# Transformer block with stick-breaking and latent attention, output projections and feed-forward

A Trainium2 kernel in Tile, and a series of changes to it. Each change is traced through the code, then its result is given.

The kernel runs a block over 1024 tokens: stick-breaking attention, latent (MLA) attention, output projections with group norms, and a feed-forward part. Float32 values are split into F32R high and low halves, and `mm3` multiplies them with three matmuls into one PSUM bank. `run_units` overlaps the softmax of the next unit with `weighted_sum` of the present one. Side work such as `project`, `embed`, the output projections and `ffn_up` is written as generators that `Fill` advances between the steps of the units. Tiles come from tagged pools with a fixed number of slots, intermediates pass through DRAM tiles such as `o_dram` and `e_dram`, and the framework derives the waits from the accesses.

## The inputs

The reference program's inputs, by name, type and shape:

~~~text
x: float32 [1, 1024, 1024]
p: float32 [1, 1, 1024, 256]
positions: int32 [1, 1024]
w_in: float32 [1, 1024, 1952]
g_pre_mix: float32 [1, 1024]
g_q_lat: float32 [1, 256]
w_q_up: float32 [1, 256, 768]
g_kv_lat: float32 [1, 128]
w_kv_up: float32 [1, 128, 1024]
g_grp_sb: float32 [1, 512]
g_grp_mla: float32 [1, 512]
w_o: float32 [1, 1024, 1024]
g_post_mix: float32 [1, 1024]
g_pre_ffn: float32 [1, 1024]
w_up: float32 [1, 1024, 5632]
conv_w: float32 [1, 3, 5632]
conv_b: float32 [1, 5632]
w_down: float32 [1, 2816, 1024]
g_post_ffn: float32 [1, 1024]
w_ple: float32 [1, 256, 1024]
g_ple_gate: float32 [1, 1024]
w_ple_gate: float32 [1, 1024, 1024]
b_ple_gate: float32 [1, 1024]
g_post_ple: float32 [1, 1024]
~~~

## The kernel

This version passes the check below. Parts that the changes do not touch are left out, as marked.

~~~python
import math
from contextlib import ExitStack
import concourse.bass as bass
import concourse.tile as tile
from concourse import mybir
from concourse.masks import make_identity
from concourse._compat import with_exitstack
F32 = mybir.dt.float32
F32R = mybir.dt.float32r
I32 = mybir.dt.int32
AF = mybir.ActivationFunctionType
ALU = mybir.AluOpType
AX = mybir.AxisListType
BF16 = mybir.dt.bfloat16
PSUM = bass.MemoryType.PSUM
P = 128
S = 1024
D = 1024
NT = 8
NK = 8
H = 512
HD = 64
DFF = 2816
NCH = DFF // P
EPS = 1e-6
NEG = -1.0e30
QL = 256
KVL = 128
ROPE = 32
LAT = QL + KVL + ROPE
QW = 96
MLA_SCALE = 96.0 ** -0.5
SB_RATE = 0.75
ML_RATE = (1.0, 0.9)
WO_RATE = (1.0, 1.5)
AHEAD = 1.0
EMBED_END = False
LATER = (500, 0, 0, 2000)
@with_exitstack
def tile_hybrid_block(ctx: ExitStack, tc: tile.TileContext, a: dict, out: bass.AP):
    nc = tc.nc
    act, dve, pool, pe, sp = nc.scalar, nc.vector, nc.gpsimd, nc.tensor, nc.sync
    const = ctx.enter_context(tc.tile_pool(name="const", bufs=1))
    stage = ctx.enter_context(tc.tile_pool(name="stage", bufs=1))
    dram = ctx.enter_context(tc.tile_pool(name="dram", bufs=1, space=bass.MemoryType.DRAM))
    o_dram = dram.tile([8, P, S], F32, name="o_dram")
    x1_dram = dram.tile([NT, P, D], F32, name="x1_dram")
    e_dram = dram.tile([NT, P, D], F32, name="e_dram")
    lat_dram = dram.tile([P, NT, LAT], F32, name="lat_dram")
    q_dram = dram.tile([4, P, NT, 2 * QW], F32, name="q_dram")
    k_dram = dram.tile([4, P, S], F32, name="k_dram")
    kr_dram = dram.tile([ROPE, S], F32, name="kr_dram")
    v_dram = dram.tile([P, NT, H], F32, name="v_dram")
    ident = const.tile([P, P], F32, name="ident")
    make_identity(nc, ident)
    ident_r = const.tile([P, P], F32R, name="ident_r")
    ones_r = const.tile([P, 2], F32R, name="ones_r")
    mask_sb = const.tile([P, P], F32R, name="mask_sb")
    mask_ml = const.tile([P, P], F32R, name="mask_ml")
    one_f = const.tile([P, 2], F32, name="one_f")
    dve.memset(one_f, 1.0)
    dve.tensor_copy(ident_r, ident)
    dve.tensor_copy(ones_r, one_f)
    def load_const(name, shape, dt=F32):
        t = const.tile(shape, dt, name="c_" + name)
        pool.dma_start(t, a[name])
        return t
    uid = [0]
    def nm(s):
        uid[0] += 1
        return f"{s}_{uid[0]}"
    def split(h, l, src, gain=None, on_pool=False):
        if gain is None:
            act.copy(h, src)
            (pool if on_pool else dve).tensor_tensor(l, src, h, ALU.subtract)
        else:
            act.activation(h, src, AF.Copy, scale=gain)
            dve.scalar_tensor_tensor(l, src, gain, h, ALU.mult, ALU.subtract)
    def load_w(src, width=512):
        w = stage.tile([P, 512], F32, tag="ws", name=nm("ws"), bufs=3)
        dst = w[:, :width]
        if len(src.shape) == 3:
            dst = dst.rearrange("p (a b) -> p a b", a=src.shape[1])
        sp.dma_start(dst, src)
        return w
    def split_w(src, width=512, gain=None, on_pool=False, where=None):
        w = load_w(src, width)
        wh = (where or stage).tile([P, 512], F32R, tag="wh", name=nm("wh"), bufs=4)
        wl = (where or stage).tile([P, 512], F32R, tag="wl", name=nm("wl"), bufs=4)
        split(wh[:, :width], wl[:, :width], w[:, :width], gain, on_pool)
        return wh, wl
    def mm3(ps, lh, ll, rh, rl, start, stop):
        pe.matmul(ps, lh, rh, start=start, stop=False)
        pe.matmul(ps, lh, rl, start=False, stop=False)
        pe.matmul(ps, ll, rh, start=False, stop=stop)
    def rstd_dve(small, ssq, count, n, tag, bufs=None):
        m = small.tile([P, n], F32, tag=tag + "m", name=nm(tag), bufs=bufs)
        y = small.tile([P, n], I32, tag=tag + "r", name=nm(tag), bufs=bufs)
        t = small.tile([P, n], F32, tag=tag + "t", name=nm(tag), bufs=bufs)
# ... lines 100 to 111 left out
    def rotate(p_, x1, x2, cs, sn, shape):
        t = [p_.tile([P] + shape, F32, tag=f"rt{i}", name=nm("rt")) for i in range(2)]
        dve.tensor_tensor(t[0], x1, sn, ALU.mult)
        dve.tensor_tensor(t[1], x2, sn, ALU.mult)
        dve.tensor_tensor(x1, x1, cs, ALU.mult)
        dve.tensor_tensor(x2, x2, cs, ALU.mult)
        dve.tensor_tensor(x1, x1, t[1], ALU.subtract)
        dve.tensor_tensor(x2, x2, t[0], ALU.add)
    cos_t = const.tile([P, NT, 16], F32, name="cos_t")
    sin_t = const.tile([P, NT, 16], F32, name="sin_t")
    class Fill:
        def __init__(self):
            self.gens = []
            self.credit = 0.0
            self.free = True
            self.added = self.done = 0
        def add(self, g, later=0):
            self.gens.append((g, later))
            self.added += 1
            return self.added
        def through(self, n):
            while self.done < n and self.gens:
                self.one()
        def one(self):
# ... lines 136 to 146 left out
            tc.cur_priority -= later
        def step(self, amount=1.0):
            self.credit = self.credit + amount if self.gens else 0.0
            while self.credit >= 1.0 and self.gens:
                self.credit -= 1.0
                self.one()
        def settle(self):
            while self.gens and not self.free:
                self.one()
            self.credit = 0.0
        def drain(self):
            while self.gens:
                self.one()
            self.credit = 0.0
# ... lines 161 to 163 left out
    def bank():
        return now["bank"]()
    def tmp(dt=F32):
        return now["tmp"](dt)
    big_a = ctx.enter_context(tc.tile_pool(name="big_a", bufs=2, reuse_waits="tile"))
    sb_scope = ExitStack()
    scope_b = ExitStack()
    big_b = scope_b.enter_context(tc.tile_pool(name="big_b", bufs=2, reuse_waits="tile"))
    ata = sb_scope.enter_context(tc.tile_pool(name="attn_a", bufs=1, side="right",
                                              reuse_waits="tile"))
    hTh = [p_.tile([P, 4, S], F32R, tag="b", name=nm("hTh")) for p_ in (big_a, big_b)]
    hTl = [p_.tile([P, 4, S], F32R, tag="b", name=nm("hTl")) for p_ in (big_a, big_b)]
    def sb_tiles(c):
        t4 = lambda tag: ata.tile([P, S], F32R, tag=tag, name=nm(tag), bufs=3)
        ka, kb = t4("ka"), t4("kb")
        kl = t4("ka" if c % 2 == 0 else "kb")
        vt = [ata.tile([P, NT, P], F32R, tag="v", name=nm("v"), bufs=3) for _ in range(2)]
        return {"k": (ka, kb), "kl": kl, "v": vt}
    def w_in_block(ci, k4):
        return a["w_in"][ci, :, k4 * 4:k4 * 4 + 4, :]
    def project(ci, consume, ths=(0, 1), ws=None):
        ws = ws or [split_w(w_in_block(ci, k4)) for k4 in range(2)]
        for th in ths:
            ps = bank()
            for k in range(NK):
                wh, wl = ws[k // 4]
                cs = slice((k % 4) * P, (k % 4) * P + P)
                sl = slice(th * H, th * H + H)
                mm3(ps, wh[:, cs], wl[:, cs], hTh[k // 4][:, k % 4, sl],
                    hTl[k // 4][:, k % 4, sl], k == 0, k == NK - 1)
                if k % 2 == 1 and k < NK - 1:
                    yield
            consume(th, ps)
            yield
    hs = (slice(0, HD), slice(HD, P))
    def to_q(tiles):
        def consume(th, ps):
            if th == 0:
                tiles["q"] = (tile4("qa", 2), tile4("qb", 2))
            sl = slice(th * H, th * H + H)
            for e in range(2):
                q = tiles["q"][e]
                split(q[hs[e], sl], q[hs[1 - e], sl], ps[hs[e], :])
        return consume
    def to_k(tiles):
        def consume(th, ps):
            sl = slice(th * H, th * H + H)
            for e in range(2):
                k = tiles["k"][e]
                split(k[hs[e], sl], tiles["kl"][hs[e], sl], ps[hs[e], :])
                pool.tensor_copy(k[hs[1 - e], sl], k[hs[e], sl])
        return consume
    def to_v(tiles):
        def consume(th, ps):
            vr = ata.tile([P, H], F32, tag="vt", name=nm("vt"), bufs=2)
            act.copy(vr, ps)
            p2 = bank()
            for j in range(4):
                pe.transpose(p2[:, j * P:(j + 1) * P], vr[:, j * P:(j + 1) * P], ident)
            pv = p2.rearrange("p (j e d) -> p j e d", j=4, e=2)
            js = slice(th * 4, th * 4 + 4)
            for e in range(2):
                vt = tiles["v"][e]
                split(vt[:, js, 0:HD], vt[:, js, HD:2 * HD], pv[:, :, e, :])
        return consume
    pairs = [sb_tiles(0)]
    with tc.tile_pool(name="pre", bufs=1) as pre, \
            tc.tile_pool(name="prep", bufs=8, space=PSUM, reuse_waits="tile") as prep:
        def pbank(tag, bufs):
            return prep.tile([P, H], F32, tag=tag, name=nm("pm"), bufs=bufs)
        now["bank"] = lambda: pbank("mm", 5)
        xs = []
        def load_x(ts):
            for t in ts:
                xt = pre.tile([P, D], F32, tag="xt", name=nm("xt"), bufs=6)
                sp.dma_start(xt, a["x"][t * P:(t + 1) * P, :])
                xs.append(xt)
# ... lines 241 to 244 left out
        posi = pre.tile([P, NT], I32, name="posi")
        pool.dma_start(posi, a["positions"])
        invf = pre.tile([P, 16], F32, name="invf")
# ... lines 248 to 253 left out
        halo = const.tile([P, 2 * NCH, 2], F32, name="halo")
        for op_, dst in ((ALU.is_gt, mask_sb), (ALU.is_ge, mask_ml)):
            mf = pre.tile([P, P], F32, name=nm("mf"))
# ... lines 257 to 260 left out
        def normed(th):
            ssq = pre.tile([P, 4], F32, tag="ssq", name=nm("ssq"), bufs=2)
            for t in range(4):
                junk = pre.tile([P, D], BF16, tag="junk", name=nm("junk"), bufs=1)
# ... lines 265 to 277 left out
        def split_of(w):
            wh = stage.tile([P, 512], F32R, tag="wh", name=nm("wh"), bufs=4)
            wl = stage.tile([P, 512], F32R, tag="wl", name=nm("wl"), bufs=4)
            split(wh, wl, w)
            return wh, wl
        posf = pre.tile([P, NT], F32, name="posf")
        ang = pre.tile([P, NT, 16], F32, name="ang")
        MAGIC = 12582912.0
# ... lines 286 to 294 left out
        def rotary():
# ... lines 296 to 298 left out
            for dst, off in ((sin_t, 0.0), (cos_t, 0.25)):
                kk = pre.tile([P, NT, 16], F32, tag="kk", name=nm("kk"), bufs=1)
                rr = pre.tile([P, NT, 16], F32, tag="rr", name=nm("rr"), bufs=1)
# ... lines 302 to 312 left out
        wlh = pre.tile([P, NK, LAT], F32R, name="wlh")
        wll = pre.tile([P, NK, LAT], F32R, name="wll")
        lat = pre.tile([P, NT, LAT], F32, name="lat")
        def latents(th):
            ts = slice(th * 4, th * 4 + 4)
            lss = pre.tile([P, 4, 2], F32, tag="lss", name=nm("lss"), bufs=2)
            for j in range(4):
# ... lines 320 to 326 left out
                j2 = pre.tile([P, QL], BF16, tag="j2", name=nm("j2"), bufs=1)
# ... lines 328 to 359 left out
        for _ in project(4, to_k(pairs[0]), (1,), kws):
            pass
        for _ in project(8, to_v(pairs[0]), (1,), vws):
            pass
    atb = sb_scope.enter_context(tc.tile_pool(name="attn_b", bufs=1, side="right",
                                              reuse_waits="tile"))
    def tile4(tag, bufs):
        return atb.tile([P, S], F32R, tag=tag, name=nm(tag), bufs=bufs)
    def pieces(n):
        return [(0, n)] if n <= H else [(0, n // 2), (n // 2, n)]
    def masked(dst, mask):
        pe.matmul(dst[:, -P:], ident_r, mask, start=False, stop=True)
    def weighted_sum(u, p_, ptr, pav, rate):
        g, w, v = u["g"], u["w"], u["v"]
        av = pav.tile([P, H], F32, tag="av", name=nm("av"))
        last = 4 * g + 3
        def transposed(j):
            tr = one_bank(ptr, "tr")
            for i in range(max(4 * g, j), last + 1):
                c = (i - 4 * g) * P
                pe.transpose(tr[:, c:c + P], w[i][:, j * P:(j + 1) * P], ident)
            return tr
        nxt = transposed(0)
        for j in range(last + 1):
            lo = max(0, j - 4 * g) * P
            tr = nxt
            th = p_.tile([P, H], F32R, tag="th", name=nm("th"), bufs=2)
            tl = p_.tile([P, H], F32R, tag="tl", name=nm("tl"), bufs=2)
            split(th[:, lo:], tl[:, lo:], tr[:, lo:])
            if j < last:
                nxt = transposed(j + 1)
            prepare.step()
            fill.step(rate)
            pe.matmul(av[:, lo:], v(j), th[:, lo:], start=j == 0, stop=False)
            pe.matmul(av[:, lo:], v(j), tl[:, lo:], start=False, stop=j == last)
            yield
        t_ = p_.tile([HD, H], F32, tag="tl", name=nm("tmp"), bufs=2)
        act.copy(t_, av[HD:, :])
        if "rs" not in u:
            dve.tensor_tensor(u["o"], av[:HD, :], t_, ALU.add)
            return
        rb = one_bank(ptr, "tr")
        for i in range(4):
            for m, r in enumerate(u["rs"]):
                pe.matmul(rb[:HD, i * P:(i + 1) * P], r[:, i:i + 1].to_broadcast([P, HD]), ident_r,
                          start=m == 0, stop=m == 1)
        dve.tensor_tensor(t_, av[:HD, :], t_, ALU.add)
        dve.tensor_tensor(u["o"], t_, rb[:HD, :], ALU.mult)
    def run_units(units, softmax, p_, ptr, pav, rates):
        def start(u):
            u["pre"](u)
            return softmax(u)
        for _ in start(units[0]):
            pass
        for n, u in enumerate(units):
            nxt = start(units[n + 1]) if n + 1 < len(units) else iter(())
            per = 4.0 / (4 * u["g"] + 4) * AHEAD
            credit = 0.0
            for _ in weighted_sum(u, p_, ptr, pav, rates[u["g"]]):
                credit += per
                while credit >= 1.0:
                    credit -= 1.0
                    next(nxt, None)
            for _ in nxt:
                pass
            if u.get("post"):
                u["post"](u)
    def psum(name, bufs, side="left"):
        cm = tc.tile_pool(name=name, bufs=bufs, space=PSUM, side=side, reuse_waits="tile")
        return cm, cm.__enter__()
    def one_bank(pool_, tag):
        return pool_.tile([P, H], F32, tag=tag, name=nm(tag))
    def cycle(makers):
        n = [0]
        def make():
            n[0] += 1
            return makers[(n[0] - 1) % len(makers)]()
        return make
    ptr = ctx.enter_context(tc.tile_pool(name="ptr", bufs=2, space=PSUM, reuse_waits="tile"))
    pav = ctx.enter_context(tc.tile_pool(name="pav", bufs=1, space=PSUM, reuse_waits="tile"))
    ppj = ctx.enter_context(tc.tile_pool(name="ppj", bufs=1, space=PSUM, reuse_waits="tile"))
    x_cm, px = psum("px", 2)
    y_cm, py = psum("py", 2, "right")
    if True:
        now["bank"] = cycle([lambda: one_bank(ppj, "pj")] + [lambda: one_bank(px, "pj")] * 2)
        now["tmp"] = lambda dt: atb.tile([P, H], dt, tag="lt", name=nm("lt"), bufs=4)
        def latent_t(j, th, lh, ll):
            src = tmp().rearrange("p (t c) -> p t c", t=4)
            sp.dma_start(src, lat_dram[:, th * 4:th * 4 + 4, j * P:(j + 1) * P])
            ps = bank()
            for t in range(4):
                pe.transpose(ps[:, t * P:(t + 1) * P], src[:, t], ident)
            split(lh, ll, ps)
        def mla_prepare(kv_only):
            if kv_only:
# ... lines 455 to 461 left out
                for th in range(2):
                    z = atb.tile([P, 2, H], F32R, tag="kc", name=nm("lkv"), bufs=2)
# ... lines 464 to 498 left out
            for th in range(2):
                ls = lq[th]
                for t in range(4):
                    qt = atb.tile([P, 8, QW], F32, tag="qt", name=nm("qt"), bufs=2)
# ... lines 503 to 518 left out
        def embed():
            pt = big_a.tile([P, NT, 256], F32, tag="b", name="pt")
            sp.dma_start(pt, a["p"].rearrange("(t p) d -> p t d", p=P))
            phl = big_a.tile([P, 2, 2, 2, H], F32R, tag="b", name="phl")
            wple = [[split_w(a["w_ple"][k * P:(k + 1) * P, i * 512:(i + 1) * 512])
                     for k in range(2)] for i in range(2)]
            for th in range(2):
                for j in range(2):
                    ps = bank()
                    for t in range(4):
                        pe.transpose(ps[:, t * P:(t + 1) * P],
                                     pt[:, th * 4 + t, j * P:(j + 1) * P], ident)
                    split(phl[:, th, 0, j], phl[:, th, 1, j], ps)
                    yield True
                ph, pl = phl[:, th, 0], phl[:, th, 1]
                for t in range(4):
                    tk = slice(t * P, t * P + P)
                    for i in range(2):
                        ps = bank()
                        for k in range(2):
                            mm3(ps, ph[:, k, tk], pl[:, k, tk], wple[i][k][0], wple[i][k][1],
                                k == 0, k == 1)
                        es = tmp()
                        act.copy(es, ps)
                        pool.dma_start(e_dram[th * 4 + t, :, i * 512:(i + 1) * 512], es)
                        yield True
        lead = [project(0, to_q(pairs[0])), mla_prepare(True)]
        while lead:
            for z in list(lead):
                if next(z, 0) == 0:
                    lead.remove(z)
        for _ in mla_prepare(False):
            pass
        kcs = []
        for i in range(2):
            kc = atb.tile([P, S + 1], F32, tag="kc", name=f"kc{i}", bufs=2)
# ... lines 555 to 557 left out
        def sb_softmax(u):
            rows = hs[u["e"]]
            g, w = u["g"], u["w"]
            z = u["tiles"]
            q, k, kl = z["q"][u["e"]], z["k"][u["e"]], z["kl"]
            for i in range(4 * g, 4 * g + 4):
# ... lines 564 to 567 left out
                for c0, c1 in pieces(n):
                    sc = one_bank(py, "sc")[:, :c1 - c0]
                    pe.matmul(sc, q[:, qs], k[:, c0:c1], start=True, stop=False)
                    pe.matmul(sc, q[rows, qs], kl[rows, c0:c1], start=False, stop=c1 < n)
                    if c1 == n:
                        masked(sc, mask_sb)
                    act.activation(kc[:, S - n + c0:S - n + c1], sc, AF.Sigmoid, scale=-0.125)
                    act.activation(w[i][:, c0:c1], sc, AF.Sigmoid, scale=0.125)
                rev = kc[:, S - n:S][:, ::-1]
                dve.tensor_tensor_scan(rev, rev, one_f[:, 0:1].to_broadcast([P, n]), 1.0,
                                       ALU.mult, ALU.mult)
                dve.tensor_tensor(w[i], w[i], kc[:, S - n + 1:S + 1], ALU.mult)
                fill.step(SB_RATE)
                yield
        units = []
        def sb_pre(u):
            c, g, e = u["c"], u["g"], u["e"]
            if e == 0 and g == 0:
                if c < 3 or EMBED_END:
                    fill.drain()
                sb_pre.o = atb.tile([P, S], F32, tag="o", name=nm("o"), bufs=2)
                if c < 3:
                    z = sb_tiles(c + 1)
                    pairs.append(z)
                    for ci, f_ in ((c + 1, to_q), (c + 5, to_k), (c + 9, to_v)):
                        fill.add(project(ci, f_(z)), LATER[0])
                else:
                    fill.add(embed(), LATER[0])
            u["tiles"] = pairs[c]
            u["v"] = lambda j: pairs[c]["v"][e][:, j, :]
            u["out"] = sb_pre.o
            u["o"] = sb_pre.o[hs[e], g * H:(g + 1) * H]
            u["w"] = {i: atb.tile([P, (i + 1) * P], F32, tag=f"w{i}", name=nm(f"w{i}"))
                      for i in range(4 * g, 4 * g + 4)}
        for c in range(4):
            for e in range(2):
                for g in range(2):
                    units.append({"c": c, "e": e, "g": g, "pre": sb_pre})
            units[-1]["post"] = lambda u: pool.dma_start(o_dram[u["c"]], u["out"])
        run_units(units, sb_softmax, atb, ptr, pav, (SB_RATE, SB_RATE))
        fill.settle()
    scope_b.close()
    x_cm.__exit__(None, None, None)
    mq_cm = tc.tile_pool(name="mla_q", bufs=1, reuse_waits="tile")
    mq = mq_cm.__enter__()
    x_cm, px = psum("px2", 1)
    now["bank"] = lambda: one_bank(ppj, "pj")
    sb_scope.close()
    shared = tc.tile_pool(name="shared", bufs=1, side="right", reuse_waits="tile")
    sh = shared.__enter__()
    def gain_row(name):
        t = sh.tile([P, D], F32, tag="gb", name=nm(name), bufs=2)
        sp.dma_start(t, a[name].to_broadcast([P, D]))
        return t
    def halves(p_):
        return [p_.tile([P, NK, H], F32R, tag="b", name=nm("bh")) for _ in range(2)]
    def group_ssq(src, sq, s, ps):
        act.activation(sq, src, AF.Square)
        dve.tensor_reduce(s[0], sq.rearrange("p c t -> p t c"), AX.X, ALU.add)
        split(s[1], s[2], s[0])
        pe.matmul(ps[:, :2], s[1], ones_r, start=True, stop=False)
        pe.matmul(ps[:, :2], s[2], ones_r, start=False, stop=True)
    def o_tile(c0, t):
        src = tmp().rearrange("p (c t) -> p c t", c=4)
        sp.dma_start(src, o_dram[c0:c0 + 4, :, t * P:(t + 1) * P].rearrange("c p t -> p c t"))
        return src
    def group_rstd(c0, ts):
        n = len(ts)
        ssm = sh.tile([P, n], F32, tag=f"ssm{n}", name=nm("ssm"))
        for j, t in enumerate(ts):
            src = o_tile(c0, t)
            sq = tmp().rearrange("p (c t) -> p c t", c=4)
            s_ = [sh.tile([P, P], dt, tag=f"s{i}", name=nm("s"))
                  for i, dt in enumerate((F32, F32R, F32R))]
            ps = bank()
            group_ssq(src, sq, s_, ps)
            dve.tensor_copy(ssm[:, j:j + 1], ps[:, 0:1])
            yield True
        return rstd_dve(sh, ssm, 512, n, f"rg{n}")
    def group_product(c0, ts, consume):
        for dh in range(2):
            ds_ = slice(dh * 512, dh * 512 + 512)
            wo = [split_w(a["w_o"][(c0 + c) * P:(c0 + c + 1) * P, ds_], 512,
                          g_grp[:, c0 + c:c0 + c + 1], where=now.get("wo")) for c in range(4)]
            yield True
            for j, t in enumerate(ts):
                src = o_tile(c0, t)
                oh = tmp(F32R).rearrange("p (c t) -> p c t", c=4)
                ol = tmp(F32R).rearrange("p (c t) -> p c t", c=4)
                act.copy(oh, src)
                pool.tensor_tensor(ol, src, oh, ALU.subtract)
                yield True
                ps = bank()
                for c in range(4):
                    pe.matmul(ps, oh[:, c], wo[c][0], start=c == 0, stop=False)
                    pe.matmul(ps, oh[:, c], wo[c][1], start=False, stop=False)
                yield
                for c in range(4):
                    pe.matmul(ps, ol[:, c], wo[c][0], start=False, stop=c == 3)
                consume(j, t, ds_, dh, ps)
                yield True
    def out_proj_sb(th, rows):
        ts = range(th * 4, th * 4 + 4)
        rsb = yield from group_rstd(0, ts)
        def consume(j, t, ds_, dh, ps):
            act.activation(rows[j][:, ds_], ps, AF.Copy, scale=rsb[:, j:j + 1])
        yield from group_product(0, ts, consume)
    def out_proj_mla(th, rows, h2):
        ts = range(th * 4, th * 4 + 4)
        rm = yield from group_rstd(4, ts)
        def consume(j, t, ds_, dh, ps):
            r = rows[j][:, ds_]
            dve.scalar_tensor_tensor(r, ps, rm[:, j:j + 1], r, ALU.mult, ALU.add)
        yield from group_product(4, ts, consume)
        hd_ = (slice(0, H), slice(H, D))
        def rstd_rows():
            ssq = sh.tile([P, 4], F32, tag="ssq", name=nm("ssq"), bufs=2)
            for j in range(4):
                junk = tmp().bitcast(BF16)
                act.activation(junk, rows[j], AF.Square, accum_out=ssq[:, j:j + 1])
            return rstd_dve(sh, ssq, D, 4, "rn", 2)
        r = rstd_rows()
        for j, t in enumerate(ts):
            dve.scalar_tensor_tensor(rows[j], rows[j], r[:, j:j + 1], g_post_mix, ALU.mult,
                                     ALU.mult)
            for h_ in hd_:
                xt = tmp()
                sp.dma_start(xt, a["x"][t * P:(t + 1) * P, h_])
                pool.tensor_tensor(rows[j][:, h_], rows[j][:, h_], xt, ALU.add)
            pool.dma_start(x1_dram[t], rows[j])
            yield True
        r = rstd_rows()
        for j in range(4):
            for k4, h_ in enumerate(hd_):
                n = tmp()
                dve.scalar_tensor_tensor(n, rows[j][:, h_], r[:, j:j + 1], g_pre_ffn[:, h_],
                                         ALU.mult, ALU.mult)
                ps = bank() if th == 0 else one_bank(ptr, "tr")
                for k in range(4):
                    pe.transpose(ps[:, k * P:(k + 1) * P], n[:, k * P:(k + 1) * P], ident)
                d = [z[:, k4 * 4:k4 * 4 + 4, j * P:(j + 1) * P] for z in h2]
                split(d[0], d[1], ps.rearrange("p (k t) -> p k t", k=4))
                yield True
    def f_tile(c):
        def two(p_, tag, bufs, first):
            if (c - first) % 2 == 0:
                f_tile.t = p_.tile([P, 2, H], F32, tag=tag, name=nm("f"), bufs=bufs)
            return f_tile.t[:, (c - first) % 2]
        if c < 8:
            return two(sh, "s4", 4, 0)
        if c < 14:
            return sh.tile([P, H], F32, tag="t2", name=nm("f"), bufs=6)
        if c < 18:
            return now["f"](c)
        return two(sh, "gb", 2, 18)
    def ffn_up(th, h2, f):
        nh, nl = h2
        todo = [(v * NCH + c, k4) for c in range(NCH) for v in range(2) for k4 in range(2)]
        ready = []
        def ahead(n):
            while len(ready) < n and todo:
                ci, k4 = todo.pop(0)
                ready.append(split_w(a["w_up"][ci, :, k4 * 4:k4 * 4 + 4, :], 512, None,
                                     now.get("light")))
        for c in range(NCH):
            ys = []
            while c >= 14 and "f" not in now or c >= 18 and "last" not in now:
                yield "wait"
            fc = f_tile(c)
            for v in range(2):
# ... lines 738 to 753 left out
                y = sh.tile([P, H], F32, tag=f"y{v}", name=nm("y"))
                if now.get("light"):
                    raw = sh.tile([P, H], F32, tag="raw", name=nm("raw"), bufs=1)
# ... lines 757 to 789 left out
    with tc.tile_pool(name="mla", bufs=1, side="right", reuse_waits="tile") as ml:
        now["tmp"] = lambda dt: sh.tile([P, H], dt, tag="t2", name=nm("t2"), bufs=6)
        now["light"] = True
        kts = [[(mq if i < 2 else ml).tile([P, S], F32R, name=nm("kt")) for _ in range(2)]
               for i in range(3)]
        turn = {}
        def mt(tag, shape, dt, bufs):
            i = turn.get(tag, 0)
            turn[tag] = (i + 1) % bufs
            p_ = mq if i < (2 if tag == "ld" else 1) else ml
            return p_.tile(shape, dt, tag=f"{tag}{i}", name=nm(tag))
# ... lines 801 to 803 left out
        def load_q(pr):
            g, c = pr // 4, pr % 4
            t = mt("qld", [P, 4, 2 * QW], F32, 2)
            sp.dma_start(t, q_dram[c, :, 4 * g:4 * g + 4, :])
            loads["q", pr] = t
        def load_k(pr):
            g, c = pr // 4, pr % 4
            n = (g + 1) * H
            for e in range(2):
                t = mt("ld", [P, S], F32, 3)
                sp.dma_start(t[:HD, :n], k_dram[c, e * HD:(e + 1) * HD, :n])
                if 2 * pr + e - 8 * g < 3:
                    sp.dma_start(t[HD:QW, :n], kr_dram[:, :n])
                loads["k", 2 * pr + e] = t
        def load_v(pr):
            g, c = pr // 4, pr % 4
            n = 4 * g + 4
            t = mt("ld", [P, NT, P], F32, 3)
            sp.dma_start(t[:, :n], v_dram[:, :n, c * P:(c + 1) * P])
            loads["v", pr] = t
        def make_k(n):
            t = loads.pop(("k", n))
            g = n // 8
            rows = QW if n - 8 * g < 3 else HD
            w = (g + 1) * H
            h, l = kts[n % 3]
            act.copy(h[:rows, :w], t[:rows, :w])
            yield
            pool.tensor_tensor(l[:rows, :w], t[:rows, :w], h[:rows, :w], ALU.subtract)
            yield
        def make_v(n):
            t = loads["v", n // 2]
            e, j = n % 2, 4 * (n // 8) + 4
            z = ml.tile([P, NT, P], F32R, tag="v", name=nm("v"), bufs=3)
            src = t[:, :j, e * HD:(e + 1) * HD]
            act.copy(z[:, :j, :HD], src)
            pool.tensor_tensor(z[:, :j, HD:], src, z[:, :j, :HD], ALU.subtract)
            vs_[n] = z
            yield
        def make_q(n):
            t = loads["q", n // 2]
            e = n % 2
            h, l = [mt("q" + x, [P, H], F32R, 2) for x in "hl"]
            ps = ptr.tile([P, H], F32, tag="tr", name=nm("tr"))
            for i in range(4):
                pe.transpose(ps[:QW, i * P:(i + 1) * P], t[:, i, e * QW:(e + 1) * QW], ident)
            act.activation(h[:QW], ps[:QW, :], AF.Copy, scale=MLA_SCALE)
            dve.scalar_tensor_tensor(l[:QW], ps[:QW, :], MLA_SCALE, h[:QW], ALU.mult,
                                     ALU.subtract)
            qs_[n] = (h, l)
            yield
        def ml_pre(u):
# ... lines 856 to 858 left out
            if e == 0:
                ml_pre.o = ml.tile([P, H], F32, tag="o", name=nm("o"), bufs=2)
# ... lines 861 to 878 left out
            u["w"] = {i: (mq if first else ml).tile([P, (i + 1) * P], F32, tag=f"w{i % 4}",
# ... lines 880 to 886 left out
        whole = lambda p_: p_.tile([P, 2, H], F32, tag="sc2", name=nm("sc"))
# ... lines 888 to 890 left out
        def ml_softmax(u):
            g, w = u["g"], u["w"]
            (qh, ql), (kh, kl) = u["q"], u["k"]
            sm = stage.tile([P, 4], F32, tag="sm", name=nm("sm"), bufs=2)
            for i in range(4 * g, 4 * g + 4):
# ... lines 896 to 898 left out
                ps = pieces(n)
                for m, (c0, c1) in enumerate(ps):
                    dst = sc[:, m, :c1 - c0]
                    pe.matmul(dst, qh[:QW, qs], kh[:QW, c0:c1], start=True, stop=False)
                    pe.matmul(dst, qh[:QW, qs], kl[:QW, c0:c1], start=False, stop=False)
                    pe.matmul(dst, ql[:QW, qs], kh[:QW, c0:c1], start=False, stop=c1 < n)
                    if c1 == n:
                        masked(dst, mask_ml)
                np_ = len(ps)
                al = sc[:, :np_, :n // np_]
                mx = stage.tile([P, 1], F32, tag="mx", name=nm("mx"), bufs=4)
                dve.tensor_reduce(mx, al, AX.XY, ALU.max, negate=True)
                act.activation(w[i].rearrange("p (a b) -> p a b", a=np_), al, AF.Exp, bias=mx,
                               accum_out=sm[:, i % 4:i % 4 + 1])
                prepare.step()
                fill.step(ML_RATE[g])
                yield
            rs = stage.tile([P, 4], F32, tag="rs", name=nm("rs"), bufs=2)
            dve.reciprocal(rs, sm)
            u["rs"] = [stage.tile([P, 4], F32R, tag="rs" + x, name=nm("rs"), bufs=2) for x in "hl"]
            dve.tensor_copy(u["rs"][0], rs)
            dve.tensor_tensor(u["rs"][1], rs, u["rs"][0], ALU.subtract)
        f0 = []
        h2 = []
        def ml_post(u):
            if u["e"] == 1:
                g = u["g"]
                pool.dma_start(o_dram[4 + u["c"] // 2, :, g * H:(g + 1) * H], u["out"])
            if u["n"] == 7:
                h2.append(halves(big_a))
                fill.add(out_proj_mla(0, rows0, h2[0]), LATER[2])
                fill.add(ffn_up(0, h2[0], f0), LATER[3])
        load_k(0)
        load_q(0)
        load_v(0)
        g_post_mix = gain_row("g_post_mix")
        g_pre_ffn = gain_row("g_pre_ffn")
        for z in (make_k(0), make_q(0), make_k(1)):
            for _ in z:
                pass
        rows0 = [sh.tile([P, D], F32, tag="s4", name=nm("row"), bufs=4) for _ in range(4)]
        fill.add(out_proj_sb(0, rows0), LATER[1])
        units = [{"n": n, "c": n % 8, "e": n % 2, "g": n // 8, "pre": ml_pre, "post": ml_post}
                 for n in range(16)]
        run_units(units, ml_softmax, ml, ptr, pav, ML_RATE)
        fill.settle()
        now["light"] = False
    mq_cm.__exit__(None, None, None)
    x_cm.__exit__(None, None, None)
    y_cm[0].__exit__(None, None, None)
    px = ctx.enter_context(tc.tile_pool(name="px3", bufs=2, space=PSUM, reuse_waits="tile"))
    py = ctx.enter_context(tc.tile_pool(name="py3", bufs=2, space=PSUM, side="right",
                                        reuse_waits="tile"))
    big_c = ctx.enter_context(tc.tile_pool(name="big_c", bufs=2, reuse_waits="tile"))
    rp = ctx.enter_context(tc.tile_pool(name="rows", bufs=1, reuse_waits="tile"))
    def bcast(name):
        t = rg.tile([P, D], F32, tag="gb", name=nm(name), bufs=3)
        sp.dma_start(t, a[name].to_broadcast([P, D]))
        return t
    def row_tile(s="row"):
        return rp.tile([P, D], F32, tag="row", name=nm(s), bufs=4)
    def xl_tile(src, n=D):
        t = rp.tile([P, n], F32, tag="xl", name=nm("xl"), bufs=4)
        sp.dma_start(t, src)
        return t
    def row_rstd(src):
        ssq = rp.tile([P, 1], F32, tag="ssq", name=nm("ssq"), bufs=4)
        junk = rp.tile([P, D], BF16, tag="junk", name=nm("junk"), bufs=1)
        act.activation(junk, src, AF.Square, accum_out=ssq)
        return rstd_dve(rp, ssq, D, 1, "rn", 4)
    def norm_transposed(row, t, dst):
        r = row_rstd(row)
        xs_ = rp.tile([P, D], F32, tag="xs", name=nm("xs"), bufs=2)
        dve.tensor_scalar(xs_, row, r, None, ALU.mult)
        for k4 in range(2):
            ps = one_bank(ptr, "tr")
            for k in range(4):
                kk = k4 * 4 + k
                pe.transpose(ps[:, k * P:(k + 1) * P], xs_[:, kk * P:(kk + 1) * P], ident)
            d = [z[:, k4 * 4:k4 * 4 + 4, t * P:(t + 1) * P] for z in dst]
            split(d[0], d[1], ps.rearrange("p (k t) -> p k t", k=4))
    def residual(row, xt, gain, dst):
        r = row_rstd(row)
        dve.scalar_tensor_tensor(row, row, r, gain, ALU.mult, ALU.mult)
        dve.tensor_tensor(row, row, xt, ALU.add)
        pool.dma_start(dst, row)
    now["bank"] = cycle([lambda: one_bank(px, "mm"), lambda: one_bank(py, "mm"),
                         lambda: one_bank(pav, "av"), lambda: one_bank(px, "mm"),
                         lambda: one_bank(py, "mm"), lambda: one_bank(ppj, "pj")])
    now["tmp"] = lambda dt: rp.tile([P, H], dt, tag="xl", name=nm("xl"), bufs=4)
    h2.append(halves(big_c))
    frest = tc.tile_pool(name="frest", bufs=1, side="right", reuse_waits="tile")
    fr = frest.__enter__()
    now["f"] = lambda c: fr.tile([P, H], F32, tag=f"f{c}", name=nm("f"))
    with tc.tile_pool(name="wo", bufs=1, side="right", reuse_waits="tile") as wo_:
        now["wo"] = wo_
        rows1 = [row_tile() for _ in range(4)]
        for _ in out_proj_sb(1, rows1):
            fill.step(WO_RATE[0])
        for _ in out_proj_mla(1, rows1, h2[1]):
            fill.step(WO_RATE[1])
    fpool = tc.tile_pool(name="fp", bufs=1, side="right", reuse_waits="tile")
    fp = fpool.__enter__()
    now["last"] = True
    rg = ctx.enter_context(tc.tile_pool(name="gains", bufs=1, reuse_waits="tile"))
    g_post_ffn = bcast("g_post_ffn")
    fill.drain()
    def ffn_down(th, f):
        rows = [row_tile("fd") for _ in range(4)]
        for dh in range(2):
            ds_ = slice(dh * 512, dh * 512 + 512)
            banks = [bank() for _ in range(4)]
            for c in range(NCH):
                wh, wl = split_w(a["w_down"][c * P:(c + 1) * P, ds_])
                fh = fp.tile([P, H], F32R, tag="fh", name=nm("fh"), bufs=2)
                fl = fp.tile([P, H], F32R, tag="fl", name=nm("fl"), bufs=2)
# ... lines 1015 to 1018 left out
            for t in range(4):
                if t % 2:
                    act.copy(rows[t][:, ds_], banks[t])
                else:
                    dve.tensor_copy(rows[t][:, ds_], banks[t])
        nt = halves((big_a, big_c)[th])
        def finish():
            for t in range(4):
                xt = xl_tile(x1_dram[th * 4 + t])
                residual(rows[t], xt, g_post_ffn, x1_dram[th * 4 + t])
                yield
                norm_transposed(rows[t], t, nt)
                yield
        fill.add(finish())
        return nt
    nts = [ffn_down(0, f0)]
    f1 = []
    for z in ffn_up(1, h2[1], f1):
# ... lines 1037 to 1043 left out
    gp = ctx.enter_context(tc.tile_pool(name="gp", bufs=1, side="right", reuse_waits="tile"))
    wg = {}
    def gate_weights():
        for dh in range(2):
            for k in range(NK):
# ... lines 1049 to 1051 left out
                else:
                    w = stage.tile([P, 512], F32, tag="ws", name=nm("ws"), bufs=3)
                    sp.dma_start(w, src)
                    wh = gp.tile([P, 512], F32R, tag=f"gh{dh}{k}", name=nm("gh"))
                    wl = gp.tile([P, 512], F32R, tag=f"gl{dh}{k}", name=nm("gl"))
# ... lines 1057 to 1082 left out
def kernel(**inputs):
# ... lines 1084 to 1087 left out
    def cols(w, n):
        k = w.shape[0] // P
        return np.ascontiguousarray(w.reshape(k, P, n, P).transpose(2, 1, 0, 3))
    def per_part(v):
        return np.ascontiguousarray(v.reshape(-1, P).T)
# ... lines 1093 to 1126 left out
    for name, v in arrays.items():
        v = np.ascontiguousarray(v)
        feed["in_" + name] = v
        aps[name] = nc.dram_tensor("in_" + name, v.shape, mybir.dt.from_np(v.dtype),
                                   kind="ExternalInput").ap()
    out = nc.dram_tensor("out_0_dram", (S, D), F32, kind="ExternalOutput").ap()
# ... lines 1133 to 1137 left out
~~~

## The check

Each version is built for the chip and then run in the instruction-level simulator with its race detector on. The run must end, and the outputs must be finite and agree with the reference within bounds. A version can fail by a data race (a PSUM bank conflict among them), a semaphore race, a deadlock, NaN or inf, wrong values, a read of memory that it has not written, or a refusal by the build. The simulator fills memory that was never written with NaN and refuses most reads of bytes that still belong to an earlier tile. Tile gives a tile its slot at its first write; tiles of one tag take their slots in the order in which the code first writes them, while other ready work may be reordered; a deadlock over slots is found when the kernel is built.

## Change 1, to the kernel above

~~~diff
--- before.py
+++ after.py
@@ -31,11 +31,11 @@
 QW = 96
 MLA_SCALE = 96.0 ** -0.5
 SB_RATE = 0.75
-ML_RATE = (1.0, 0.9)
-WO_RATE = (1.0, 1.5)
+ML_RATE = (0.6, 0.6)
+WO_RATE = 1.5
 AHEAD = 1.0
 EMBED_END = False
-LATER = (500, 0, 0, 2000)
+LATER = (500, 0, 0, 1000, 2000)
 @with_exitstack
 def tile_hybrid_block(ctx: ExitStack, tc: tile.TileContext, a: dict, out: bass.AP):
     nc = tc.nc
@@ -44,6 +44,7 @@
     stage = ctx.enter_context(tc.tile_pool(name="stage", bufs=1))
     dram = ctx.enter_context(tc.tile_pool(name="dram", bufs=1, space=bass.MemoryType.DRAM))
     o_dram = dram.tile([8, P, S], F32, name="o_dram")
+    mix_dram = dram.tile([NT, P, D], F32, name="mix_dram")
     x1_dram = dram.tile([NT, P, D], F32, name="x1_dram")
     e_dram = dram.tile([NT, P, D], F32, name="e_dram")
     lat_dram = dram.tile([P, NT, LAT], F32, name="lat_dram")
@@ -666,18 +667,22 @@
                     pe.matmul(ps, ol[:, c], wo[c][0], start=False, stop=c == 3)
                 consume(j, t, ds_, dh, ps)
                 yield True
-    def out_proj_sb(th, rows):
+    def out_proj_sb(th):
         ts = range(th * 4, th * 4 + 4)
         rsb = yield from group_rstd(0, ts)
         def consume(j, t, ds_, dh, ps):
-            act.activation(rows[j][:, ds_], ps, AF.Copy, scale=rsb[:, j:j + 1])
+            ms = tmp()
+            act.activation(ms, ps, AF.Copy, scale=rsb[:, j:j + 1])
+            pool.dma_start(mix_dram[t, :, ds_], ms)
         yield from group_product(0, ts, consume)
-    def out_proj_mla(th, rows, h2):
+    def out_proj_mla(th, row_tile, h2):
         ts = range(th * 4, th * 4 + 4)
         rm = yield from group_rstd(4, ts)
+        rows = [row_tile() for _ in range(4)]
         def consume(j, t, ds_, dh, ps):
-            r = rows[j][:, ds_]
-            dve.scalar_tensor_tensor(r, ps, rm[:, j:j + 1], r, ALU.mult, ALU.add)
+            mx = tmp()
+            sp.dma_start(mx, mix_dram[t, :, ds_])
+            dve.scalar_tensor_tensor(rows[j][:, ds_], ps, rm[:, j:j + 1], mx, ALU.mult, ALU.add)
         yield from group_product(4, ts, consume)
         hd_ = (slice(0, H), slice(H, D))
         def rstd_rows():
@@ -926,8 +931,10 @@
                 pool.dma_start(o_dram[4 + u["c"] // 2, :, g * H:(g + 1) * H], u["out"])
             if u["n"] == 7:
                 h2.append(halves(big_a))
-                fill.add(out_proj_mla(0, rows0, h2[0]), LATER[2])
-                fill.add(ffn_up(0, h2[0], f0), LATER[3])
+                fill.add(out_proj_mla(0, lambda: sh.tile([P, D], F32, tag="s4", name=nm("row"),
+                                                         bufs=4), h2[0]), LATER[2])
+                ml_pre.need = fill.add(out_proj_sb(1), LATER[3])
+                fill.add(ffn_up(0, h2[0], f0), LATER[4])
         load_k(0)
         load_q(0)
         load_v(0)
@@ -936,11 +943,11 @@
         for z in (make_k(0), make_q(0), make_k(1)):
             for _ in z:
                 pass
-        rows0 = [sh.tile([P, D], F32, tag="s4", name=nm("row"), bufs=4) for _ in range(4)]
-        fill.add(out_proj_sb(0, rows0), LATER[1])
+        fill.add(out_proj_sb(0), LATER[1])
         units = [{"n": n, "c": n % 8, "e": n % 2, "g": n // 8, "pre": ml_pre, "post": ml_post}
                  for n in range(16)]
         run_units(units, ml_softmax, ml, ptr, pav, ML_RATE)
+        fill.through(ml_pre.need)
         fill.settle()
         now["light"] = False
     mq_cm.__exit__(None, None, None)
@@ -992,11 +999,8 @@
     now["f"] = lambda c: fr.tile([P, H], F32, tag=f"f{c}", name=nm("f"))
     with tc.tile_pool(name="wo", bufs=1, side="right", reuse_waits="tile") as wo_:
         now["wo"] = wo_
-        rows1 = [row_tile() for _ in range(4)]
-        for _ in out_proj_sb(1, rows1):
-            fill.step(WO_RATE[0])
-        for _ in out_proj_mla(1, rows1, h2[1]):
-            fill.step(WO_RATE[1])
+        for _ in out_proj_mla(1, row_tile, h2[1]):
+            fill.step(WO_RATE)
     fpool = tc.tile_pool(name="fp", bufs=1, side="right", reuse_waits="tile")
     fp = fpool.__enter__()
     now["last"] = True
~~~

The change passes the `out_proj_sb` results of both halves through a new `mix_dram`, moves `out_proj_sb(1)` into `fill` during the MLA units, and retunes rates and priorities. Two things are to be checked: whether every `mix_dram` block is written by `out_proj_sb` before `out_proj_mla` reads it, and whether the slots behind `tmp` and tag "s4" suffice, in first-write order, for `ms`, `mx` and the later `rows`.

`out_proj_sb` stores 4 × 2 blocks of `mix_dram` per half. `out_proj_sb(0)` has 30 yields; before `ml_post` of unit 7, 36 softmax steps and 32 of `weighted_sum` earn 40 calls at 0.6, so its stores precede the queueing of `out_proj_mla(0, ...)`. For the second half, `fill.through(ml_pre.need)` runs `out_proj_sb(1)` out. `ffn_up` behind it cannot fill the count instead, since `fill` advances only its first generator, `gens[0]`, until that one ends. `mix_dram` is a pool tile, so each load waits for its store.

One product step holds `src`, `oh`, `ol` and `ms` or `mx`: 4 tiles against six "t2" slots, and later against four "xl" slots. `ms` is freed by its store, `mx` by the add. The four `rows` fill "s4" and are last read inside `out_proj_mla(0, ...)`; the "s4" and "t2" tiles of `f_tile` come with `ffn_up`, queued last. In `wo_`, `out_proj_mla(1, ...)` takes its 4 `wh` slots with `out_proj_sb(1)` finished, and "rg4r" passes from `rsb` to `rm`.

Verdict: it passes the check.

Result: the version passed the check.

## Change 2, on top of change 1

~~~diff
--- before.py
+++ after.py
@@ -947,7 +947,6 @@
         units = [{"n": n, "c": n % 8, "e": n % 2, "g": n // 8, "pre": ml_pre, "post": ml_post}
                  for n in range(16)]
         run_units(units, ml_softmax, ml, ptr, pav, ML_RATE)
-        fill.through(ml_pre.need)
         fill.settle()
         now["light"] = False
     mq_cm.__exit__(None, None, None)
~~~

The change removes the call `fill.through(ml_pre.need)` after the MLA units, so that only `fill.settle()` stands between them and the closing of their pools. Two things are to be checked: whether all `mix_dram` writes of `out_proj_sb(1)` are issued before `out_proj_mla(1)` reads those blocks, and whether any generator left in `fill` at that point holds no tile or bank of a pool that closes.

The 92 steps after unit 7 (28 in `ml_softmax`, 64 in `weighted_sum`) earn 55 calls at 0.6. `out_proj_mla(0, ...)` uses 43, its closing call included, so `out_proj_sb(1)` stands 12 of 30 yields in, at t = 6 of dh 0. `fill.step(WO_RATE)` gives it 1.5 calls per yield of `out_proj_mla(1, ...)`, so its stores stay ahead of the `mx` loads. Its tiles lie in `stage` and `sh`, which stay open.

The two generators now interleave. During the four `group_rstd` yields `out_proj_sb(1)` gets 6 calls; the sixth puts its dh 1 weights into all 4 `wh` slots of `wo_`. `rm` needs the single "rg4r" slot, held by `rsb`. `out_proj_mla` then wants 4 more `wh`, and its loads fill the 3 `ws` slots.

Tag "xl" has 4 slots. `oh` and `ol` of `out_proj_mla` keep 2, waiting for weights. `src` and `oh` of `out_proj_sb(1)` at t = 5 take 2, and its `ol` gets none. That `ol` waits for the first pair, the pair for `wh`, and `wh` for products needing that `ol`.

Verdict: it deadlocks.

Result: the version deadlocked.

~~~text
DeadlockException: Deadlock detected!
Tile wh_1913_7457 (needed by I-7459, InstActivation from kernel.py::78) is waiting for a slot of tag 'wh' of pool 'wo' (bufs=4); all of that tag's slots are held by wh_1894_7412, wh_1897_7418, wh_1900_7424, wh_1903_7430.
Tile ws_1921_7473 (needed by I-7474, InstDMACopy from kernel.py::85) is waiting for a slot of tag 'ws' of pool 'stage' (bufs=3); all of that tag's slots are held by ws_1912_7455, ws_1915_7461, ws_1918_7467.
Tile rg4_1906_7435 (needed by I-7438, InstTensorScalarPtr from kernel.py::102) is waiting for a slot of tag 'rg4r' of pool 'shared' (bufs=1); all of that tag's slots are held by rg4_1793_7060.
[cut]
~~~

## Change 3, to the kernel above

~~~diff
--- before.py
+++ after.py
@@ -395,16 +395,7 @@
             yield
         t_ = p_.tile([HD, H], F32, tag="tl", name=nm("tmp"), bufs=2)
         act.copy(t_, av[HD:, :])
-        if "rs" not in u:
-            dve.tensor_tensor(u["o"], av[:HD, :], t_, ALU.add)
-            return
-        rb = one_bank(ptr, "tr")
-        for i in range(4):
-            for m, r in enumerate(u["rs"]):
-                pe.matmul(rb[:HD, i * P:(i + 1) * P], r[:, i:i + 1].to_broadcast([P, HD]), ident_r,
-                          start=m == 0, stop=m == 1)
-        dve.tensor_tensor(t_, av[:HD, :], t_, ALU.add)
-        dve.tensor_tensor(u["o"], t_, rb[:HD, :], ALU.mult)
+        dve.tensor_tensor(u["o"], av[:HD, :], t_, ALU.add)
     def run_units(units, softmax, p_, ptr, pav, rates):
         def start(u):
             u["pre"](u)
@@ -590,9 +581,9 @@
                     z = sb_tiles(c + 1)
                     pairs.append(z)
                     for ci, f_ in ((c + 1, to_q), (c + 5, to_k), (c + 9, to_v)):
-                        fill.add(project(ci, f_(z)), LATER[0])
+                        fill.add(project(ci, f_(z)))
                 else:
-                    fill.add(embed(), LATER[0])
+                    fill.add(embed())
             u["tiles"] = pairs[c]
             u["v"] = lambda j: pairs[c]["v"][e][:, j, :]
             u["out"] = sb_pre.o
~~~

The change makes `weighted_sum` end with one add into `u["o"]` for all units, dropping the branch that used `u["rs"]`, and queues `project` and `embed` without the `LATER[0]` priority offset. Two things are to be checked: whether the MLA output in `o_dram` carries the softmax normalization that later code expects, and whether slots and banks are still freed in first-write order when the fill work has default priority.

`ml_softmax` writes `w[i]` with `AF.Exp, bias=mx` and collects each row's sum in `sm` through `accum_out`; `w[i]` itself is not divided. The reciprocal goes into `u["rs"]`. The removed lines spread it over 64 rows in `rb` and applied it with `dve.tensor_tensor(u["o"], t_, rb[:HD, :], ALU.mult)`. Now `u["o"]` is `av[:HD, :]` plus `t_`, so each MLA head enters `o_dram` multiplied by its own sum for that token.

The later norm does not cancel this. `group_rstd(4, ts)` gathers 4 × 128 channels, which is 8 heads of 64, and `rstd_dve(sh, ssm, 512, n, f"rg{n}")` gives one factor per token. It removes a scale common to all 8 heads, while the sums differ from head to head, so heads with flat attention outweigh the others.

`LATER[0]` is 500 and the default `later` is 0. Priority chooses among ready work; first writes within a tag keep code order and reads still wait for their writers. No value changes there. The missing division makes the MLA half of the projection wrong.

Verdict: it gives wrong values.

Result: the version gave wrong values.

~~~text
output 0 (1, 1024, 1024): relative error 1.869e-01 (under 2e-2 is asked for); farthest at (0, 871, 501): 0.05142471194267273 for -4.083298206329346
~~~
